# A change to a kernel

A Trainium2 kernel in raw Bass. Each change is traced through the code before it is run; then its result is given, and at the end why.

## The inputs

From the reference program:

~~~python
D_MODEL = 1024
BATCH = 1
SEQ = 512
DEPTH = 2
N_BRANCHES = 4
BRANCH_WIDTH = D_MODEL // 4
HEAD_DIM = 64
N_HEADS = BRANCH_WIDTH // HEAD_DIM
HGRN_CHUNK = 64
IDX_HEADS = 8
IDX_DIM = 32
TOPK_MAX = 256
Q_BLOCK = 128
ROPE_THETA = 10000.0
RWKV_W_LORA = 32
RWKV_A_LORA = 32
RWKV_V_LORA = 32
RWKV_G_LORA = 64
RWKV_COLS = 3 * BRANCH_WIDTH + RWKV_W_LORA + RWKV_A_LORA + RWKV_G_LORA
D_FF = 4 * D_MODEL
NORM_EPS = 1e-6
RWKV_GN_EPS = 64e-5
MASK_VALUE = -1e30
COL_SIZES = (
    BRANCH_WIDTH, BRANCH_WIDTH, BRANCH_WIDTH, BRANCH_WIDTH,
    BRANCH_WIDTH, BRANCH_WIDTH, BRANCH_WIDTH,
    IDX_HEADS * IDX_DIM, IDX_DIM, IDX_HEADS,
    RWKV_COLS,
    BRANCH_WIDTH, BRANCH_WIDTH, BRANCH_WIDTH, N_HEADS,
    N_BRANCHES * D_MODEL,
)
IN_COLS = sum(COL_SIZES)
kernel_name = 'hybrid_gated_hgrn2_dsa_rwkv7_fox'
F32 = jnp.float32
_drawn_inputs = setup_inputs
def setup_inputs(seed: int = 0) -> dict:
    key = jax.random.key(seed)
    ks = jax.random.split(key, 32)
    W = BRANCH_WIDTH
    def nrm(k, shape, scale):
        return scale * jax.random.normal(k, shape, F32)
    def gain(k, n):
        return 1.0 + nrm(k, (DEPTH, n), 0.02)
    return {
        'x': nrm(ks[0], (BATCH, SEQ, D_MODEL), 1.0),
        'norm_mix_pre': gain(ks[1], D_MODEL),
        'norm_mix_post': gain(ks[2], D_MODEL),
        'norm_mlp_pre': gain(ks[3], D_MODEL),
        'norm_mlp_post': gain(ks[4], D_MODEL),
        'w_in': nrm(ks[5], (DEPTH, D_MODEL, IN_COLS), D_MODEL ** -0.5),
        'w_branch': nrm(ks[6], (DEPTH, N_BRANCHES, W, D_MODEL), W ** -0.5),
        'w_out': nrm(ks[7], (DEPTH, D_MODEL, D_MODEL), D_MODEL ** -0.5),
        'hgrn_lb_logits': nrm(ks[8], (DEPTH, W), 1.0),
        'hgrn_norm_w': gain(ks[9], HEAD_DIM),
        'fox_f_bias': 2.0 + nrm(ks[10], (DEPTH, N_HEADS), 0.5),
        'rwkv_mu': jax.random.uniform(ks[11], (DEPTH, RWKV_COLS), F32),
        'rwkv_w0': -3.0 + nrm(ks[12], (DEPTH, W), 1.0),
        'rwkv_w2': nrm(ks[13], (DEPTH, RWKV_W_LORA, W), 0.5 * RWKV_W_LORA ** -0.5),
        'rwkv_a0': nrm(ks[14], (DEPTH, W), 0.5),
        'rwkv_a2': nrm(ks[15], (DEPTH, RWKV_A_LORA, W), RWKV_A_LORA ** -0.5),
        'rwkv_g2': nrm(ks[16], (DEPTH, RWKV_G_LORA, W), RWKV_G_LORA ** -0.5),
        'rwkv_k_k': 0.85 + nrm(ks[17], (DEPTH, W), 0.05),
        'rwkv_k_a': 1.0 + nrm(ks[18], (DEPTH, W), 0.05),
        'rwkv_r_k': nrm(ks[19], (DEPTH, N_HEADS, HEAD_DIM), 0.1),
        'rwkv_ln_w': gain(ks[20], W),
        'rwkv_ln_b': nrm(ks[21], (DEPTH, W), 0.02),
        'rwkv_v0': nrm(ks[22], (DEPTH - 1, W), 0.5),
        'rwkv_v1': nrm(ks[23], (DEPTH - 1, W, RWKV_V_LORA), W ** -0.5),
        'rwkv_v2': nrm(ks[24], (DEPTH - 1, RWKV_V_LORA, W), RWKV_V_LORA ** -0.5),
        'w_up': nrm(ks[25], (DEPTH, D_MODEL, D_FF), D_MODEL ** -0.5),
        'w_down': nrm(ks[26], (DEPTH, D_FF, D_MODEL), D_FF ** -0.5),
    }
def setup_inputs(seed=0):
    import zlib
    import numpy as np
    out = dict(_drawn_inputs(seed))
    spreads = {}
    factors = {'norm_mlp_pre': 2.72,
     'norm_mlp_post': 2.907,
     'hgrn_norm_w': 13.517,
     'rwkv_ln_w': 19.107,
     'rwkv_ln_b': 18.539,
     'norm_mix_post': 2.749,
     'fox_f_bias': 5.521,
     'rwkv_r_k': 4.058}
    for name, (base, spread) in spreads.items():
        noise = np.random.default_rng([zlib.crc32(name.encode()), seed]).standard_normal(out[name].shape)
        drawn = base * np.exp(spread * noise) if base else spread * noise
        out[name] = jnp.asarray(drawn.astype(out[name].dtype))
    for name, factor in factors.items():
        out[name] = (out[name] * factor).astype(out[name].dtype)
    return out
~~~

## The kernel

This version passes the check below. Parts that the changes do not touch are left out, as marked.

~~~python
import numpy as np
import concourse.bass as bass
from concourse import mybir
from contextlib import ExitStack
LAYERS, T, D = 2, 512, 1024
P = 128
KT = D // P
W = D // 4
HD = 64
H = W // HD
NT = T // P
FT = W // P
IH, IDIM, TOPK = 8, 32, min(256, T // 4)
QUARTERS = 4
EPS, GN_EPS = 1e-6, 64e-5
NEG = -8e30
TAKEN = -3e38
# ... lines 18 to 31 left out
RAW = ("af", "aq", "ag", "ai")
# ... lines 33 to 40 left out
DENSE = [(name, i) + UNIT[name] for name, i0, i1 in ORDER for i in range(i0, i1)]
MLP0 = len(DENSE)
BANK0 = -MLP0 % 4
INDEX = {(n, i): k for k, (n, i, _, _) in enumerate(DENSE)}
TAKEN_BY = {e: [sum(x[3] == e for x in DENSE[:k + 1]) for k in range(MLP0)] for e in ("act", "dve")}
# ... lines 46 to 65 left out
SLOT = [slot_of(c) for c in range(CHUNKS)]
# ... lines 67 to 76 left out
def schedule():
    reach, taken, gated = {}, {}, {}
    at = 0
    def place(key, steps, limit):
        nonlocal at
        at = max(at, min(at + steps, END[INDEX[limit]]))
        reach[key], taken[key], gated[key] = at, at - TAKE_LAG, at - GATE_LAG
# ... lines 84 to 86 left out
        at = max(at, end)
# ... lines 88 to 90 left out
    for lv in range(8):
        place(("a_level", lv), FILL["a_level"][lv], ("cl", 0))
    for c in range(NT + 1):
        place(("a_keys", c), FILL["a_keys"], ("cl", 0))
    for c in range(NT):
        place(("a_chunk", c), FILL["a_chunk"], ("cl", 0))
    for i in range(2):
        place(("a_norm", i), FILL["a_norm"], ("cl", 0))
    all_of("B", ("bv", 1))
    for r in range(7):
        place(("b_rope", r), FILL["b_rope"][r], ("branch0", KT - 1))
    for i in range(3 * IH):
        place(("b_ix", i), FILL["b_ix"], ("branch0", KT - 1))
    for r in range(TOPK // 8):
        place(("b_topk", r), FILL["b_topk"][r // 8] + 2 * (r == TOPK // 8 - 1), ("gate1", 3))
    taken[("b_topk", TOPK // 8 - 1)] = at
    held = at
    for i in range(16):
        for n in range(2):
            place(("b_att", i, n), FILL["b_att"][n][i % 2], ("gate1", 3))
            taken[("b_att", i, n)] = held
    all_of("C", ("gate1", 3))
    place("c_start", FILL["c_start"], ("gate2", 2))
    for i in range(2):
        place(("c_prep", i), FILL["c_prep"][i], ("gate2", 2))
    for c in range(NT):
        for n in range(2):
            place(("c_mask", c, n), FILL["c_mask"], ("gate2", 2))
        for lv in range(1, 7):
            for n in range(2):
                place(("c_level", c, lv, n), FILL["c_level"][n], ("gate2", 2))
        for i in range(3):
            place(("c_out", c, i), FILL["c_out"][i], ("gate2", 2))
# ... lines 124 to 132 stand in the diff
            place(("d_att", i, n), FILL["d_att"][n], ("gate3", 3))
            taken[("d_att", i, n)] = held
    all_of("branches", ("branch3", KT - 1))
    all_of("rest", ("out", KT - 1))
    return reach, taken, gated
# ... lines 138 to 144 stand in the diff
                ("foxb", 1), ("mu", 7), ("w0", 2), ("a0", 2), ("kk", 2), ("ka", 2), ("rk", 2), ("lnw", 2),
                ("lnb", 2), ("v0", 2), ("flag", 1)):
    PC[name] = _n
    _n += n
# ... lines 149 to 151 left out
for name, n in (("ones", P), ("eps", 1), ("ident", P), ("blk", P), ("roth", P), ("roti", P), ("rep", P), ("reprot", P),
                ("cneg", P), ("slt", P), ("sle", P), ("sgt", P), ("sel", H), ("seg", T)):
# ... lines 154 to 157 left out
LEVELS = [2 ** i for i in range(7)]
def constants():
# ... lines 160 to 172 left out
    put("cneg", np.where(j > i, NEG, 0.0))
# ... lines 174 to 197 left out
    def at(self, layer, k):
        return self.handle, layer * self.per_layer + k
# ... lines 200 to 202 left out
def trunk_kernel(nc, x_in, wproj, wmerge, wrest, par_in, con_in, mask_in, rope_in, out):
# ... lines 204 to 206 left out
    MUL, ADD, SUB = ALU.mult, ALU.add, ALU.subtract
    ctx = ExitStack()
    with ctx:
# ... lines 210 to 212 left out
        def signal(name, per_layer):
            signals.append(Signal(ctx.enter_context(nc.semaphore(name)), name, per_layer))
            return signals[-1]
# ... lines 216 to 229 left out
        slab = sb("slab", [P, 20, FT * T])
# ... lines 231 to 250 left out
        col = sb("col", [P, 8, 8])
# ... lines 252 to 255 left out
        def S(i, half=None):
            v = slab[:, i, :].rearrange("p (t n) -> p t n", t=FT)
            return v if half is None else v[:, half, :]
        def C(name, lo=0, hi=P, n=P):
            return con[lo:hi, CC[name]:CC[name] + n]
        def pcol(name, i=0, lo=0, hi=P):
            return par[lo:hi, PC[name] + i:PC[name] + i + 1]
# ... lines 263 to 300 left out
        dense_done = signal("dense_done", UNITS)
        w_hi_done = signal("weights_hi_ready", CHUNKS)
        w_split = signal("weights_split", CHUNKS)
        act_took = signal("act_took_dense", ACT0)
        dve_took = signal("dve_took_dense", DVE0 + 16 * QUARTERS)
        relu_done = signal("relu_ready", 8 * QUARTERS)
        hid_hi = signal("hidden_hi_ready", 8 * QUARTERS)
        dve_step = signal("dve_step", 202)
        act_step = signal("act_step", 9)
        in_sq = signal("entry_squared", 2 * KT)
        entry_added = signal("entry_squares_added", 1)
        o_sq = signal("out_squared", KT + 4)
        d_sq = signal("down_squared", KT + 4)
        out_half = signal("out_first_half_done", 4)
        down_half = signal("down_first_half_done", 4)
# ... lines 316 to 368 left out
        at_pv = signal("attention_ready", 2 * NT)
        at_o = signal("attention_taken", 2 * NT)
        d_abs = signal("d_forget_logit_ready", 1)
        d_ln = signal("d_softplus_ready", 1)
# ... lines 373 to 379 stand in the diff
        c_kf = signal("c_key_factor_ready", 1)
        c_g = signal("c_gate_ready", 2)
        c_vh = signal("c_value_hidden_ready", 1)
# ... lines 383 to 426 left out
        def _(sp):
            def load(c, src):
                sp.dma_start(wload(SLOT[c]), src[:, :, 0:CH].rearrange("a p n -> (a p) n")).then_inc(w_arrived[SLOT[c]], 16)
# ... lines 430 to 485 left out
        def _(pe):
# ... lines 487 to 489 left out
            with pe.Fori(0, LAYERS) as L:
# ... lines 491 to 499 left out
                def begin(d):
# ... lines 501 to 510 left out
                    if d >= 4:
                        taker = DENSE[d - 4][3]
                        pe.wait_ge(*{"act": act_took, "dve": dve_took}[taker].at(L, TAKEN_BY[taker][d - 4]))
                def dense(place_):
                    for s_ in range(step[0], REACH[place_]):
                        d = sum(e <= s_ for e in END)
                        name, i, kind, _ = DENSE[d]
                        k = s_ - (END[d - 1] if d else 0)
                        c = CHUNK_OF[d]
                        src = u if name in RAW or name == "out" else hn
                        if k == 0:
                            begin(d)
                        if name == "bs":
                            pe.wait_ge(*h_norm.at(L, k + 1))
                        o_ = bank(d)
                        if kind == "tm":
                            tt = 2 * i + k // 4
                            pair = SLOT[c - i]
                            for k_ in (2 * (k % 4), 2 * (k % 4) + 1):
                                ins = product3(o_[:, (tt % 2) * W:(tt % 2 + 1) * W].rearrange("p (a n) -> p a n", a=2),
                                               [h[:, k_, tt * P:(tt + 1) * P] for h in src],
                                               [w[:, pair:pair + 2, k_ * P:(k_ + 1) * P] for w in wsp], k_ == 0, k_ == KT - 1)
                        elif kind == "br":
                            ins = product3(o_[:, :], weights(c, i % 4 * FT + k), [v[:, int(name[-1]) % 2, k, :] for v in y],
                                           k == 0, k == FT - 1)
                        else:
                            ins = product3(o_[:, :], weights(c, k), [v[:, k, :] for v in src], k == 0, k == KT - 1)
                        if s_ + 1 == END[d]:
                            ins.then_inc(*dense_done.up())
                    step[0] = REACH[place_]
                def enter():
                    for n in range(2):
                        for pair in range(2):
                            if n == 0:
                                pe.wait_ge(*w_split.at(L, 2 * pair + 2))
                            for k in range(KT):
# ... lines 547 to 552 left out
                                if (n, pair, k) == (1, 1, 3):
                                    pe.wait_ge(*entry_added.at(L, 1))
                                    mm(ps[5][:, :], C("ones"), xsq[:, 0, :]).then_inc(*sumsq.up())
# ... lines 556 to 561 left out
                def attention(which, q, k, v, pt):
                    base = 16 * which
                    def logits(p):
                        b, t = divmod(p, FT)
                        n = (b + 1) * P
                        if p:
                            pe.wait_ge(*at_mx.at(L, base + 2 * p))
                        last = which == 0
                        for side in range(2):
                            lo = side * HD
                            ins = mm(ps[4 + side][:, 0:n], q[lo:lo + HD, t, b * P:(b + 1) * P], k[lo:lo + HD, t, 0:n],
                                     start=True, stop=last)
                            if last:
                                ins.then_inc(*at_lg.up())
                        if not last:
                            for side in range(2):
                                mm(ps[4 + side][:, b * P:n], ident_r, cneg_r, start=False, stop=True).then_inc(*at_lg.up())
                    def transposed(i):
# ... lines 580 to 582 left out
                        for j in range(i // H + 1):
                            ins = pe.transpose(ps[6][:, j * P:(j + 1) * P], S(6 + i % 4 // 2, i % 2)[:, j * P:(j + 1) * P],
                                               C("ident"))
                        ins.then_inc(*at_tr.up())
                    def outputs(p):
                        b, t = divmod(p, FT)
                        pe.wait_ge(*at_pt.at(L, base + 2 * p + 2))
                        if t == 0 and (b >= 2 or which):
                            pe.wait_ge(*at_o.at(L, which * NT + b - 1))
                        o0 = b % 2 * 256 + t * P
                        for j in range(b + 1):
                            for side in range(2):
                                i, h = 2 * p + side, 2 * t + side
                                ins = mm(ps[7][side * HD:(side + 1) * HD, o0:o0 + P], v[:, j, h * HD:(h + 1) * HD],
                                         S(pt + i % 4 // 2, i % 2)[:, j * P:(j + 1) * P], start=j == 0, stop=j == b)
# ... lines 598 to 605 stand in the diff
                        dense(("bd"[which] + "_att", 2 * p, 1))
                        if p:
                            outputs(p - 1)
                        dense(("bd"[which] + "_att", 2 * p + 1, 0))
                        transposed(2 * p + 1)
                        dense(("bd"[which] + "_att", 2 * p + 1, 1))
                    if which == 0:
# ... lines 613 to 624 left out
                dense("A0")
                pe.wait_ge(once, ONCE)
                pe.wait_ge(*rstd_done.at(L, 1))
                for tt in range(NT):
                    ins = pe.transpose(ps[7][:, tt * P:(tt + 1) * P], rstd[:, tt * P:(tt + 1) * P], C("ident"))
                ins.then_inc(*rstd_tr.up())
                dense("A")
                pe.wait_ge(*rstd_col.at(L, 1))
                E, k_ = S(5), S(1)
                for lv in range(8):
                    dense(("a_level", lv))
# ... lines 636 to 667 left out
                pe.wait_ge(*act_took.at(L, TAKEN_BY["act"][INDEX[("ai", 1)]]))
# ... lines 669 to 688 left out
                dense(("a_norm", 0))
                pe.wait_ge(*a_sq.at(L, 2))
                for t in range(FT):
                    mm(ps[4 + t][:, :], C("blk"), S(19, t), start=True, stop=True).then_inc(*a_ss.up())
                dense(("a_norm", 1))
                dense("B")
                pe.wait_ge(*a_var.at(L, 1))
                pe.wait_ge(*act_took.at(L, TAKEN_BY["act"][INDEX[("bs", 0)]]))
                for tt in range(NT):
                    ins = pe.transpose(ps[7][:, tt * P:(tt + 1) * P], small[:, tt * P:(tt + 1) * P], C("ident"))
                ins.then_inc(*b_iwt.up())
                for r, (src, t, con_name) in enumerate(((8, 0, "roth"), (8, 1, "roth"), (9, 0, "roth"), (9, 1, "roth"),
# ... lines 701 to 703 left out
                    mm(ps[4 + r % 2][:, :], C(con_name), S(src, t), start=True, stop=True).then_inc(*b_rot.up())
                    dense(("b_rope", r))
                mm(ps[6][:, :], C("rep", 0, IDIM), small[0:IDIM, :], start=True, stop=True).then_inc(*b_rep.up())
                pe.wait_ge(*b_rope.at(L, 5))
                mm(ps[4][:, :], C("reprot", 0, IDIM), small[0:IDIM, :], start=True, stop=True).then_inc(*b_rot.up())
                dense(("b_rope", 6))
# ... lines 710 to 712 left out
                for b in range(1, NT):
                    for t in range(2):
                        if n_ix:
                            pe.wait_ge(*b_relu.at(L, n_ix))
                        for j in range(4):
                            lo = j * IDIM
                            mm(ps[4 + j][:, 0:(b + 1) * P], S(11)[lo:lo + IDIM, t, b * P:(b + 1) * P],
                               S(0, 1)[lo:lo + IDIM, 0:(b + 1) * P], start=True, stop=True).then_inc(*b_ix.up())
# ... lines 721 to 727 stand in the diff
                dense("C")
# ... lines 729 to 735 stand in the diff
                dense("c_start")
                pe.wait_ge(*at_o.at(L, NT))
                pe.wait_ge(*c_sg.at(L, 3))
                pe.wait_ge(*c_vhc.at(L, 1))
# ... lines 740 to 743 left out
                for t in range(FT):
                    pe.wait_ge(*c_sq.at(L, t + 1))
                    mm(ps[4 + t][:, :], C("blk"), S(5, t), start=True, stop=True).then_inc(*c_ss.up())
                dense(("c_prep", 0))
                for t in range(FT):
                    pe.wait_ge(*c_vgs.at(L, 2))
                    pe.wait_ge(*c_bsq.at(L, 1 + t))
                    mm(ps[6 + t][:, :], C("blk"), S(0, t), start=True, stop=True).then_inc(*c_ss.up())
                dense(("c_prep", 1))
                pe.wait_ge(*c_til.at(L, 1))
                n_tr = 0
                for src in (8, 5, 14):
                    for half in range(2):
                        if n_tr >= 4:
                            pe.wait_ge(*c_tru.at(L, n_tr - 3))
                        for cc in range(2):
                            for t in range(FT):
                                ins = pe.transpose(ps[4 + n_tr % 4][:, cc * 256 + t * P:cc * 256 + (t + 1) * P],
                                                   S(src)[:, t, (2 * half + cc) * P:(2 * half + cc + 1) * P], C("ident"))
# ... lines 763 to 859 left out
                for t in range(FT):
                    mm(ps[4 + t][:, :], C("blk"), S(3, t), start=True, stop=True).then_inc(*c_mean.up())
                dense(("c_norm", 0))
                for t in range(FT):
# ... lines 864 to 866 left out
                    mm(ps[6 + t][:, :], C("blk"), S(5, t), start=True, stop=True).then_inc(*c_var.up())
# ... lines 868 to 883 left out
                pe.wait_ge(*act_took.at(L, TAKEN_BY["act"][INDEX[("dv", 1)]]))
# ... lines 885 to 906 left out
                for n in range(2):
                    for m in range(4, KT):
# ... lines 909 to 915 left out
                        if (n, m) == (1, 4):
                            pe.wait_ge(*act_took.at(L, TAKEN_BY["act"][outs]))
                            pe.wait_ge(*o_total.at(L, 1))
                            half_sum(4, 0, True, True, tmp[:, 0, :])
                        elif (n, m) == (1, 7):
                            pe.wait_ge(*act_took.at(L, TAKEN_BY["act"][outs + 4]))
# ... lines 922 to 957 left out
                mm(ps[1][:, :], C("ones"), xsq[:, 0, :]).then_inc(*sumsq.up())
# ... lines 959 to 978 left out
        def _(act):
            fn = act.activation
            def link(ins, sig=act_step):
                ins.then_inc(*sig.up())
                act.wait_ge(*sig.at(L, sig.count))
# ... lines 984 to 990 left out
            for n in range(2):
                for m in range(KT):
                    act.wait_ge(x_tiles.handle, n * KT + m + 1)
                    fn(u[0][:, m, HALF[n]], x[:, m, HALF[n]], ACT.Copy, scale=pcol("pre", m)).then_inc(h_hi.handle, 1)
# ... lines 995 to 998 left out
            with act.Fori(0, LAYERS) as L:
# ... lines 1000 to 1024 left out
                place = [0]
                def gate_free(n, m):
                    g = n * 2 + m // 4 - 1
                    if g >= 0:
                        n_, m_ = g // 2, g % 2 * 4 + m % 4
                        if n_:
                            act.wait_ge(*merged.at(L, (n_ - 1) * KT + m_ + 1))
                        else:
                            act.wait_ge(*product.at(L, TAKEN_BY["dve"][INDEX[("branch0", m_)]]))
                split_at = [0]
                def take(place_):
                    take_steps(TAKEN_TO[place_], REACH[place_] - TAKE_LAG)
                def take_steps(steps, split_steps=0):
                    while place[0] < MLP0 and END[place[0]] <= steps:
# ... lines 1039 to 1041 left out
                        if by == "act":
# ... lines 1043 to 1049 left out
                            ins.then_inc(*act_took.up())
                        elif name in ("af", "ag"):
                            act.wait_ge(*dve_took.at(L, TAKEN_BY["dve"][d]))
# ... lines 1053 to 1056 left out
                        place[0] += 1
                        split_to(place[0])
# ... lines 1059 to 1069 left out
                def norm_rstd(total, done, b, cols=slice(0, T), **bias):
                    act.wait_ge(*sumsq.at(L, total))
                    link(fn(rstd[:, cols], ps[b][:, cols], ACT.Ln, scale=1.0 / D, **bias))
                    fn(rstd[:, cols], rstd[:, cols], ACT.Exp, scale=-0.5).then_inc(*rstd_done.up())
                    assert rstd_done.count == done
                def attention(which, pt):
                    base = 16 * which
                    def transposed(i):
# ... lines 1078 to 1081 left out
                        take(("bd"[which] + "_att", i, 1))
                    def exps(i):
                        n = (i // H + 1) * P
                        buf = S(6 + i % 4 // 2, i % 2)
                        act.wait_ge(*at_mx.at(L, base + i + 1))
                        fn(buf[:, 0:n], buf[:, 0:n], ACT.Exp, scale=-1.0, bias=col[:, 1, i % 4:i % 4 + 1],
# ... lines 1088 to 1099 stand in the diff
                            attn_out(which, p // FT - 1)
# ... lines 1101 to 1107 stand in the diff
                    take_steps(REACH[("bd"[which] + "_att", 15, 1)])
                    if which:
                        attn_out(which, NT - 1)
                def lora_taken(i_, b):
                    act.wait_ge(*c_lw.at(L, i_ + 1))
                    t = i_ % FT
                    fn(S(2 + i_ // FT, t), ps[b][:, :], ACT.Sigmoid, bias=pcol("w0" if i_ < FT else "a0", t)).then_inc(*c_sg.up())
                def attn_out(which, b):
                    act.wait_ge(*at_pv.at(L, which * NT + b + 1))
                    if b == 0 and which:
                        act.wait_ge(*dense_done.at(L, INDEX[("branch1", KT - 1)] + 1))
# ... lines 1119 to 1126 left out
                split_to(INDEX[("aq", 0)] + 1)
                norm_rstd(1, 1, 5, bias=C("eps", n=1))
                act.wait_ge(*lb_in.at(L, 1))
                fn(col[:, 7, 0:4], col[:, 6, 0:4], ACT.Exp).then_inc(*lb_exp.up())
                take_steps(END[INDEX[("aq", 0)]])
# ... lines 1132 to 1134 left out
                take("A0")
# ... lines 1136 to 1164 left out
                for c in range(NT):
                    act.wait_ge(*a_tr.at(L, c + 1))
                    fn(kh_[:, c, :], ps[4][:, 0:256], ACT.Copy).then_inc(*a_tr_used.up())
                    take(("a_keys", c + 1))
                for c in range(NT):
# ... lines 1170 to 1172 left out
                    take(("a_chunk", c))
# ... lines 1174 to 1176 left out
                take(("a_norm", 0))
# ... lines 1178 to 1181 left out
                take("B")
                take(("b_rope", 0))
# ... lines 1184 to 1186 left out
                for r in range(1, 7):
                    take(("b_rope", r))
                n_ix = 0
                for b in range(1, NT):
                    for j in range(IH):
                        n = (b + 1) * P
                        act.wait_ge(*b_ix.at(L, n_ix + 1))
                        if n_ix >= 2:
                            act.wait_ge(*b_acc.at(L, n_ix - 1))
# ... lines 1196 to 1202 stand in the diff
                act.wait_ge(*c_vh.at(L, 1))
                fn(S(11, 0)[0:32, :], ps[5][0:32, :], ACT.Copy).then_inc(*c_vhc.up())
                for t in range(FT):
                    fn(S(5, t), S(13, t), ACT.Square, scale=pcol("kk", t)).then_inc(*c_sq.up())
                for t in range(FT):
                    act.wait_ge(*c_vg.at(L, t + 1))
                    fn(S(6, t), ps[6 + t][:, :], ACT.Sigmoid, bias=pcol("v0", t)).then_inc(*c_vgs.up())
                take("C")
                for t in range(FT):
                    fn(S(4, t), S(13, t), ACT.Copy, scale=pcol("kk", t))
                act.wait_ge(*c_sg.at(L, 4))
                for t in range(FT):
                    ins = fn(S(0, t), S(3, t), ACT.Identity, scale=pcol("ka", t), bias=col[:, 5, 6 + t:7 + t])
# ... lines 1216 to 1222 left out
                fn(col[:, 3, :], col[:, 4, :], ACT.Exp, scale=-fade).then_inc(*c_exd.up())
                split_to(INDEX[("gate1", 4)] + 1)
# ... lines 1225 to 1228 left out
                take("c_start")
                take(("c_prep", 0))
                take(("c_prep", 1))
# ... lines 1232 to 1280 left out
                fn(s5, s5, ACT.Ln, bias=C("ones", SM_F, SM_F + H, 1)).then_inc(*d_ln.up())
# ... lines 1282 to 1290 left out
                def out_taken(m, n=None):
# ... lines 1292 to 1299 left out
                    if n != 0:
                        fn(mix[:, m, cols], b_, ACT.Copy).then_inc(*act_took.up())
# ... lines 1302 to 1337 left out
                def split_ahead(q, b, j, times):
                    c = MLP_CHUNK0 + 16 * b + j + AHEAD
                    s_ = SLOT[c]
                    act.wait_ge(w_arrived[s_], L * (16 * LOADS[s_]) + q * 64 + 16 * LOADED[c])
                    fn(wchunk(0, s_), wload(s_), ACT.Copy).then_inc(*w_hi_done.up(times))
# ... lines 1343 to 1392 left out
        def _(pool):
# ... lines 1394 to 1401 left out
            with pool.Fori(0, LAYERS) as L:
# ... lines 1403 to 1410 left out
                def add_square(squares, j, m):
# ... lines 1412 to 1414 left out
                    pool.tensor_tensor(rstd[:, :], rstd[:, :], tmp[:, m % 4, :], ADD).then_inc(*added.up())
                first_out = CHUNK_OF[INDEX[("out", 0)]]
                for c in range(AHEAD + 1, MLP_CHUNK0 + AHEAD + 1):
# ... lines 1418 to 1420 left out
                    for d in range(MLP0):
                        name, m, kind, _ = DENSE[d]
                        if kind == "br" and name != "branch0" and CHUNK_OF[d] == c - AHEAD - ((name, m // 4) == ("branch1", 0)):
                            pool.wait_ge(*product.at(L, TAKEN_BY["dve"][d]))
                            pool.tensor_tensor(acc[:, m, :], acc[:, m, :], tmp[:, m % 4, :], ADD).then_inc(*merged.up())
# ... lines 1426 to 1436 left out
                for j in range(16):
# ... lines 1438 to 1440 left out
                    if j < KT - 1:
                        if j:
                            pool.wait_ge(*xsummed.at(L, j))
                        pool.tensor_tensor(xsq[:, 0, :], xsq[:, 0, :], xsq[:, j + 1, :], ADD).then_inc(*xsummed.up())
        @block.vector
        def _(dve):
            tt, ts, stt = dve.tensor_tensor, dve.tensor_scalar, dve.scalar_tensor_tensor
            def link(ins, sig=dve_step):
                ins.then_inc(*sig.up())
                dve.wait_ge(*sig.at(L, sig.count))
            dve.wait_ge(cleared, 1)
            dve.wait_ge(par_first, 16)
            for i, (n, k0, k1) in enumerate(X_PARTS):
                dve.wait_ge(x_loaded[i], 16)
                dve.sem_inc(x_tiles.handle, k1 - k0)
                for m in range(k0, k1):
# ... lines 1457 to 1459 left out
                    for c in {(0, 0): (0,), (0, 7): (2,)}.get((n, m), ()):
# ... lines 1461 to 1463 left out
                        tt(wchunk(1, SLOT[c]), wload(SLOT[c]), wchunk(0, SLOT[c]).bitcast(f32), SUB).then_inc(w_split.handle, 1)
            dve.wait_ge(once, ONCE)
            dve.tensor_copy(ident_r, C("ident"))
            dve.tensor_copy(cneg_r, C("cneg"))
            dve.tensor_copy(sel_r, C("sel", n=H)).then_inc(tables_rounded, 1)
# ... lines 1469 to 1472 left out
            with dve.Fori(0, LAYERS) as L:
                def carry_wait():
                    dve.sem_inc(carrier, 1)
                def norm_raw(m):
                    if m >= 4:
                        dve.wait_ge(*h_norm.at(L, m - 3))
                    stt(tmp[:, m % 4, :], x[:, m, :], pcol("pre", m), rstd[:, :], MUL, MUL).then_inc(*h_raw.up())
                def norm_lo(m):
                    dve.wait_ge(*h_norm_hi.at(L, m + 1))
                    tt(hn[1][:, m, :], tmp[:, m % 4, :], hn[0][:, m, :].bitcast(f32), SUB).then_inc(*h_norm.up())
                def residual_enter(done, src, gain, part, split_gain, first, n, between={}):
# ... lines 1484 to 1486 left out
                    def scale(m):
                        stt(src[:, m, cols], src[:, m, cols], pcol(gain, m), rstd[:, cols], MUL, MUL).then_inc(*dve_step.up())
                        base[m] = dve_step.count
                    def add(m):
                        dve.wait_ge(*dve_step.at(L, base[m]))
                        tt(x[:, m, cols], x[:, m, cols], src[:, m, cols], ADD).then_inc(*x_tiles.up())
# ... lines 1493 to 1505 left out
                def split(src, hi, lo, sig):
                    link(dve.tensor_copy(hi, src))
                    tt(lo, src, hi.bitcast(f32), SUB).then_inc(*sig.up())
                place = [0]
                def gated(place_):
                    gated_to(GATED_TO[place_])
                def gated_to(steps):
                    while place[0] < MLP0 and END[place[0]] <= steps:
                        d = place[0]
                        name, m, kind, _ = DENSE[d]
                        if kind == "br":
                            n, g_ = int(name[-1]), tmp[:, m % 4, :]
                            dve.wait_ge(*dense_done.at(L, d + 1))
                            dve.wait_ge(*act_took.at(L, TAKEN_BY["act"][INDEX[(f"gate{n}", m)]]))
                            tt(g_ if n else acc[:, m, :], ps[(BANK0 + d) % 4][:, :], g_, MUL).then_inc(*product.up())
                            if n == 3 and m >= 2:
                                split_merged(m - 2)
                        place[0] += 1
# ... lines 1524 to 1547 left out
                tt(col[:, 6, 2:4], lb1, col[:, 5, 0:2], SUB).then_inc(*lb_in.up())
# ... lines 1549 to 1562 left out
                ts(slab[:, 2, :], slab[:, 2, :], 2.0 ** -63, None, ALU.max).then_inc(*a_prep.up())
# ... lines 1564 to 1568 left out
                for m in range(KT):
# ... lines 1570 to 1572 left out
                    if m == 3:
                        taken_raw("ag", 0)
                        dve.wait_ge(*a_ln.at(L, 1))
                        for t in range(FT):
                            carry_wait()
# ... lines 1578 to 1582 left out
                def exponents(n):
# ... lines 1584 to 1587 left out
                    tt(ee[:, :, 1, :], bb[:, :, 1, :], beta, SUB).then_inc(*a_diff.up())
# ... lines 1589 to 1599 left out
                for lv in range(8):
                    for c in range(NT):
                        dve.wait_ge(*a_sc.at(L, lv * NT + c + 1))
                        if lv == 0:
                            tt(heads(AT[c]), heads(ps[4 + c][:, :]), over_heads(C("ident")), MUL).then_inc(*a_sc_used.up())
                        else:
                            carry_wait()
                            n_ = LEVELS[lv - 1]
# ... lines 1608 to 1635 left out
                gated("B")
                dve.wait_ge(*act_took.at(L, TAKEN_BY["act"][INDEX[("bv", 1)]]))
                dve.wait_ge(*rope_in_.at(L, 16))
                r_ = 0
                for src, cs in ((S(8), 1), (S(9), 1), (S(11), 2)):
                    for t in range(FT):
                        dve.wait_ge(*b_rot.at(L, r_ + 1))
                        link(tt(S(0, 0), ps[4 + r_ % 2][:, :], S(cs, 1), MUL))
                        link(tt(src[:, t, :], src[:, t, :], S(cs, 0), MUL))
                        link(tt(src[:, t, :], src[:, t, :], S(0, 0), ADD), b_rope)
                        gated(("b_rope", r_))
# ... lines 1647 to 1651 left out
                link(tt(S(0, 1), S(0, 1), S(0, 0), ADD), b_rope)
                dve.wait_ge(*b_iwc.at(L, 1))
                def scores(b):
                    return S(4 + (b - 1) // 2, (b - 1) % 2)[:, 0:(b + 1) * P]
                n_ix = 0
                for b in range(1, NT):
                    n = (b + 1) * P
                    sc = scores(b)
                    for j in range(IH):
                        dve.wait_ge(*b_relu.at(L, n_ix + 1))
                        r9 = S(3, n_ix % 2)[:, 0:n]
                        if j == 0:
                            ins = ts(sc, r9, iw[:, b, j:j + 1], None, MUL)
                        else:
                            ins = stt(sc, r9, iw[:, b, j:j + 1], sc, MUL, ADD)
                        link(ins, b_acc)
# ... lines 1668 to 1702 stand in the diff
                        tb = slice(b * P, (b + 1) * P)
                        tt(y[1][:, 1, :, tb], ps[7][:, b % 2 * 256:b % 2 * 256 + 256].rearrange("p (t n) -> p t n", t=FT),
                           y[0][:, 1, :, tb].bitcast(f32), SUB).then_inc(*at_o.up())
                    def probs(i):
                        n = (i // H + 1) * P
                        buf = S(6 + i % 4 // 2, i % 2)[:, 0:n]
                        dve.wait_ge(*at_ex.at(L, base + i + 1))
                        link(dve.reciprocal(col[:, 6, i % 4:i % 4 + 1], col[:, 2, i % 4:i % 4 + 1]))
                        ts(buf, buf, col[:, 6, i % 4:i % 4 + 1], None, MUL).then_inc(*at_p.up())
                    def masked(i):
                        b, h = divmod(i, H)
                        n = (b + 1) * P
                        buf = S(6 + i % 4 // 2, i % 2)[:, 0:n]
                        dve.wait_ge(*at_lg.at(L, base + i + 1))
                        if i >= 4:
                            dve.wait_ge(*at_tr.at(L, base + i - 3))
                        carry_wait()
# ... lines 1720 to 1742 stand in the diff
                    link(dve.tensor_tensor_scan(S(1, t), con[:, CC["seg"]:CC["seg"] + T], S(2, t), 0.0, MUL, ADD))
                cc = slab[:, 1, :].rearrange("p (b n) -> p b n", n=P)
                mid = col[:, 0, :]
                end = col[:, 1, :]
                mid4 = mid.rearrange("p (t c) -> p t c", t=FT)
                fac4 = col[:, 4, :].rearrange("p (t c) -> p t c", t=FT)
                dve.tensor_copy(mid, cc[:, :, P // 2 - 1])
                link(dve.tensor_copy(end, cc[:, :, P - 1]))
                link(tt(cc, cc, mid[:, :, None].to_broadcast([P, FT * NT, P]), SUB))
                tt(slab[:, 2, :], slab[:, 1, :], slab[:, 2, :], SUB)
                link(tt(col[:, 4, :], end, mid, SUB))
                gated_to(REACH["c_start"])
                dve.wait_ge(*c_vgs.at(L, 2))
                link(tt(fac4[:, :, 0:NT - 1], fac4[:, :, 0:NT - 1], mid4[:, :, 1:NT], ADD))
                link(tt(slab[:, 7, :], v1st[:, :, :].rearrange("p t n -> p (t n)"), slab[:, 14, :], SUB))
                link(stt(slab[:, 7, :], slab[:, 6, :], pcol("flag"), slab[:, 7, :], MUL, MUL))
                link(tt(slab[:, 14, :], slab[:, 14, :], slab[:, 7, :], ADD), c_ex)
                dve.wait_ge(*c_ss.at(L, 2))
                for t in range(FT):
                    ins = ts(S(5, t), ps[4 + t][:, :], 1e-24, None, ALU.max)
# ... lines 1763 to 1765 left out
                for t in range(FT):
                    stt(S(0, t), S(12, t), pcol("rk", t), S(13, t), MUL, MUL).then_inc(*c_bsq.up())
                gated(("c_prep", 0))
# ... lines 1769 to 1773 left out
                stt(slab[:, 7, :], slab[:, 7, :], -1.0, slab[:, 4, :], MUL, MUL)
# ... lines 1775 to 1786 left out
                for c in range(NT):
# ... lines 1788 to 1790 left out
                    for i in range(6):
# ... lines 1792 to 1797 left out
                        else:
                            carry_wait()
# ... lines 1800 to 1803 left out
                        if i == 3:
                            dve.wait_ge(*c_mu.at(L, 6 * c + 2))
                            carry_wait()
                            dve.copy_predicated(heads(XT_), level(0, 0), heads(LTm)).then_inc(*c_x1.up())
                    for lv in range(1, 7):
                        dve.wait_ge(*c_pp.at(L, 6 * c + lv))
                        carry_wait()
# ... lines 1811 to 1825 left out
                    for t in range(FT):
                        ins = ts(st[:, t, :], st[:, t, :], col[:, 3, t * NT + c:t * NT + c + 1], None, MUL)
                    link(ins, c_st)
                    gated(("c_out", c, 2))
                dve.wait_ge(*c_mean.at(L, 2))
                for t in range(FT):
                    ins = stt(S(3, t), ps[4 + t][:, :], -1.0 / HD, S(3, t), MUL, ADD)
                link(ins, c_cen)
                dve.wait_ge(*c_var.at(L, 2))
                for t in range(FT):
                    ins = ts(S(5, t), ps[6 + t][:, :], 1.0 / HD, GN_EPS, MUL, ADD)
# ... lines 1837 to 1839 left out
                for t in range(FT):
                    ins = ts(S(3, t), S(3, t), pcol("lnw", t), pcol("lnb", t), MUL, ADD)
                link(ins)
                link(tt(slab[:, 3, :], slab[:, 3, :], slab[:, 0, :], ADD))
# ... lines 1844 to 1847 left out
                gated("D")
                dve.wait_ge(*dense_done.at(L, INDEX[("branch0", KT - 1)] + 1))
                split(S(3), y[0][:, 0, :, :], y[1][:, 0, :, :], y_ready)
                f_, t5, c5 = small[SM_F:SM_F + H, :], S(13, 0)[SM_F:SM_F + H, :], S(13, 1)[SM_F:SM_F + H, :]
                link(ts(f_, f_, pcol("foxb", 0, SM_F, SM_F + H), None, ADD))
                stt(t5, f_, -1.0, f_, MUL, ALU.max).then_inc(*d_abs.up())
                link(ts(f_, f_, 0.0, None, ALU.min))
                gated_to(END[INDEX[("branch2", 1)]])
                dve.wait_ge(*d_ln.at(L, 1))
                link(tt(t5, t5, f_, SUB))
                carry_wait()
# ... lines 1859 to 1865 stand in the diff
                split_merged(KT - 2)
                split_merged(KT - 1)
                def gather(total, n, k, sig):
                    return tt(total[:, HALF[n]], total[:, HALF[n]], tmp[:, k, HALF[n]], ADD).then_inc(*sig.up())
# ... lines 1870 to 1872 left out
                link(tt(t0[:, HALF[0]], t0[:, HALF[0]], rstd[:, HALF[0]], ADD))
                for k in range(1, 4):
                    dve.wait_ge(*o_sq.at(L, 5 + k))
                    gather(t0, 0, k, o_total if k == 3 else dve_step)
                    dve.wait_ge(*(o_total.at(L, 1) if k == 3 else dve_step.at(L, dve_step.count)))
                dve.wait_ge(*o_sq.at(L, 9))
                tt(t0[:, HALF[1]], t0[:, HALF[1]], rstd[:, HALF[1]], ADD).then_inc(*o_total.up())
# ... lines 1880 to 1886 left out
                carry_wait()
                def hidden(q, b, m, times):
# ... lines 1889 to 1894 left out
                    tt(u[1][:, m, :], r_, u[0][:, m, :].bitcast(f32), SUB).then_inc(*u_ready.up(times))
                def added_down(q, b, m, times):
                    dve.wait_ge(*dense_done.at(L, q * 16 + (MLP0 + 16 * b + 8 + m + 1)))
                    tt(acc[:, m, :], acc[:, m, :], ps[4 + m % 4][:, :], ADD).then_inc(*dve_took.up(times))
# ... lines 1899 to 1916 left out
                stt(v_, v_, EPS * D / P, v_, MUL, MUL).then_inc(*v_ready.up())
# ... lines 1918 to 1922 left out
                for k in range(4):
# ... lines 1924 to 1927 left out
                    dve.wait_ge(*(d_total.at(L, 1) if k == 3 else dve_step.at(L, dve_step.count)))
# ... lines 1929 to 2001 left out
~~~

## The check

Each version is built for the chip and then run in the instruction-level simulator with its race detector on. The run must end, and the outputs must be finite and agree with the reference within bounds. A version can fail by a data race, a semaphore race, a deadlock, NaN or inf, wrong values, a read of memory that it has not written, or a refusal by the build. The simulator fills memory that was never written with NaN and refuses most reads of bytes that still belong to an earlier tile.

## Change 1, to the kernel above

~~~diff
--- before.py
+++ after.py
@@ -124,9 +124,9 @@
     for i in range(2):
         place(("c_norm", i), FILL["c_norm"], ("dv", 1))
     all_of("D", ("gate2", 3))
-    for i in range(2):
-        place(("d_prep", i), FILL["d_prep"], ("gate3", 3))
-    taken[("d_prep", 1)] = at
+    for i in range(3):
+        place(("d_prep", i), FILL["d_prep"][i], ("gate3", 3))
+    taken[("d_prep", 2)] = at
     held = at
     for i in range(16):
         for n in range(2):
@@ -138,7 +138,7 @@
 TAKE_LAG, GATE_LAG = 4, 2
 FILL = {"a_level": (8, 8, 8, 8, 8, 8, 8, 8), "a_keys": 2, "a_chunk": 2, "a_norm": 4, "b_rope": (8, 4, 4, 3, 3, 3, 3), "b_ix": 1, "b_topk": (5, 6),
         "b_att": ((1, 1), (1, 0)), "c_start": 4, "c_prep": (16, 13), "c_mask": 1, "c_level": (1, 1), "c_out": (1, 1, 1), "c_norm": 4,
-        "d_prep": 20, "d_att": (1, 1)}
+        "d_prep": (20, 10, 10), "d_att": (1, 1)}
 REACH, TAKEN_TO, GATED_TO = schedule()
 PC, _n = {}, 0
 for name, n in (("pre", 8), ("post", 8), ("mpre", 8), ("mpost", 8), ("hgw", 1), ("lb0", 2), ("lb1", 2),
@@ -373,7 +373,7 @@
         d_c = signal("d_cumulated", 1)
         d_bc = signal("d_cumulated_broadcast", H)
         d_bcu = signal("d_broadcast_taken", H)
-        c_mix = signal("c_shifted", 4)
+        c_mix = signal("c_shifted", 7)
         c_act = signal("c_lora_hidden_ready", 1)
         c_lw = signal("c_lora_out_ready", 4)
         c_sg = signal("c_lora_out_taken", 4)
@@ -598,8 +598,14 @@
                         if t == FT - 1:
                             ins.then_inc(*at_pv.up())
                     logits(0)
+                    if which == 1:
+                        dense(("d_prep", 2))
+                    if which == 0:
+                        dense(("b_topk", TOPK // 8 - 3))
+                        logits(1)
+                        dense(("b_topk", TOPK // 8 - 1))
                     for p in range(8):
-                        if p + 1 < 8:
+                        if p + 1 < 8 and (which or p):
                             logits(p + 1)
                         dense(("bd"[which] + "_att", 2 * p, 0))
                         transposed(2 * p)
@@ -721,7 +727,6 @@
                         n_ix += 4
                         dense(("b_ix", n_ix - 1))
                 pe.wait_ge(*b_relu.at(L, n_ix))
-                dense(("b_topk", TOPK // 8 - 1))
                 attention(0, S(8), S(9), slab[:, 10, :].rearrange("p (c n) -> p c n", c=NT), 0)
                 pe.wait_ge(*at_pt.at(L, 16))
                 lora_out(2, 6)
@@ -729,7 +734,7 @@
                 pe.wait_ge(*c_sg.at(L, 1))
                 lora_out(3, 4)
                 pe.wait_ge(*c_sg.at(L, 2))
-                pe.wait_ge(*c_mix.at(L, 2))
+                pe.wait_ge(*c_mix.at(L, 3))
                 for t in range(FT):
                     ins = mm(ps[5][0:32, :], v1w[:, t, :], S(14, t), start=t == 0, stop=t == 1)
                 ins.then_inc(*c_vh.up())
@@ -1088,12 +1093,19 @@
                            accum_out=col[:, 2, i % 4:i % 4 + 1]).then_inc(*at_ex.up())
                     exps(0)
                     exps(1)
+                    if which == 1:
+                        take(("d_prep", 2))
+                    if which == 0:
+                        take(("b_topk", TOPK // 8 - 2))
+                        exps(2)
+                        exps(3)
+                        take(("b_topk", TOPK // 8 - 1))
                     for p in range(8):
                         transposed(2 * p)
-                        if p + 1 < 8:
+                        if p + 1 < 8 and (which or p):
                             exps(2 * p + 2)
                             exps(2 * p + 3)
-                        elif which == 0:
+                        elif p + 1 == 8 and which == 0:
                             act.wait_ge(*c_mix.at(L, 1))
                             fn(S(15, 0)[0:32, :], S(15, 0)[0:32, :], ACT.Tanh).then_inc(*c_act.up())
                         if p % FT == 0 and p:
@@ -1101,7 +1113,7 @@
                         transposed(2 * p + 1)
                     if which == 0:
                         fn(S(15, 0)[64:128, :], S(15, 0)[64:128, :], ACT.Sigmoid)
-                        act.wait_ge(*c_mix.at(L, 4))
+                        act.wait_ge(*c_mix.at(L, 7))
                         lora_taken(0, 4)
                         lora_taken(1, 5)
                         attn_out(which, NT - 1)
@@ -1196,7 +1208,7 @@
                         fn(S(3, n_ix % 2)[:, 0:n], ps[4 + j % 4][:, 0:n], ACT.Relu).then_inc(*b_relu.up())
                         n_ix += 1
                         take(("b_ix", n_ix - 1))
-                take(("b_topk", TOPK // 8 - 1))
+                take(("b_topk", TOPK // 8 - 3))
                 attention(0, 0)
                 lora_taken(2, 6)
                 lora_taken(3, 4)
@@ -1668,35 +1680,12 @@
                         n_ix += 1
                         gated(("b_ix", n_ix - 1))
                     link(tt(sc[:, b * P:n], sc[:, b * P:n], C("cneg"), ADD))
-                for r in range(TOPK // 8):
-                    for b in range(1, NT):
-                        n = (b + 1) * P
-                        sc = scores(b)
-                        carry_wait()
-                        ins = dve.max(col[:, b, :], sc)
-                    link(ins)
-                    gated_to(GATED_TO[("b_topk", r)] - 2)
-                    carry_wait()
-                    for b in range(1, NT):
-                        n = (b + 1) * P
-                        sc = scores(b)
-                        ins = dve.match_replace(sc, col[:, b, :], sc, TAKEN)
-                    link(ins)
-                    gated(("b_topk", r))
-                for b in range(1, NT):
-                    n = (b + 1) * P
-                    sc = scores(b)
-                    ins = ts(sc, sc, -2e38, NEG, ALU.is_gt, MUL)
-                link(ins)
-                def c_shift(i, s_, n_):
-                    src = S(s_)[:, 0:n_, :]
-                    dd = S(2)[:, 0:n_, :]
-                    tt(dd[:, :, 1:T], src[:, :, 0:T - 1], src[:, :, 1:T], SUB)
-                    link(ts(dd[:, :, 0:1], src[:, :, 0:1], -1.0, None, MUL))
-                    for t in range(n_):
-                        ins = stt(src[:, t, :], dd[:, t, :], pcol("mu", 2 * i + t), src[:, t, :], MUL, ADD)
-                    link(ins, c_mix)
-                def softmax(which, bias, between=()):
+                def c_shift(i, s_, t):
+                    src, dd = S(s_, t), S(2, t)
+                    tt(dd[:, 1:T], src[:, 0:T - 1], src[:, 1:T], SUB)
+                    link(ts(dd[:, 0:1], src[:, 0:1], -1.0, None, MUL))
+                    link(stt(src, dd, pcol("mu", 2 * i + t), src, MUL, ADD), c_mix)
+                def softmax(which, bias, between=(), around=None):
                     base = 16 * which
                     def out_lo(b):
                         dve.wait_ge(*y_hi.at(L, which * NT + b + 1))
@@ -1720,23 +1709,61 @@
                         dve.tensor_tensor_reduce(out=buf, in0=ps[4 + i % 2][:, 0:n], in1=bias(b, h, n), scale=-HD ** -0.5,
                                                  scalar=3e38, op0=ADD, op1=ALU.min, accum_out=col[:, 1, i % 4:i % 4 + 1])\
                             .then_inc(*at_mx.up())
-                    masked(0)
-                    masked(1)
+                    if around:
+                        around(masked, probs)
+                    else:
+                        masked(0)
+                        masked(1)
+                        gated(("d_prep", 1))
                     for p in range(8):
                         for i in (2 * p, 2 * p + 1):
-                            probs(i)
-                        if p + 1 < 8:
+                            if i >= 4 or not around:
+                                probs(i)
+                        if p + 1 < 8 and (p or not around):
                             masked(2 * p + 2)
                             masked(2 * p + 3)
                         for i in (2 * p, 2 * p + 1):
                             gated(("bd"[which] + "_att", i, 1))
                         if p < len(between):
+                            if p == 0:
+                                dve.wait_ge(*act_took.at(L, TAKEN_BY["act"][INDEX[("cl", 0)]]))
                             c_shift(*between[p])
                         if p % FT == 0 and p:
                             out_lo(p // FT - 1)
                     out_lo(NT - 1)
-                dve.wait_ge(*act_took.at(L, TAKEN_BY["act"][INDEX[("cl", 0)]]))
-                softmax(0, lambda b, h, n: C("cneg") if b == 0 else scores(b), ((3, 15, 1), (2, 14, 2), (1, 13, 2), (0, 12, 2)))
+                def top_k(masked, probs):
+                    top = {1: col[:, 0, :], 2: col[:, 3, :], 3: col[:, 4, :]}
+                    for r in range(TOPK // 8):
+                        if r == TOPK // 8 - 3:
+                            masked(0)
+                            masked(1)
+                        elif r == TOPK // 8 - 1:
+                            probs(0)
+                            probs(1)
+                            masked(2)
+                            masked(3)
+                        for b in range(1, NT):
+                            n = (b + 1) * P
+                            sc = scores(b)
+                            carry_wait()
+                            ins = dve.max(top[b], sc)
+                        link(ins)
+                        gated_to(GATED_TO[("b_topk", r)] - 2)
+                        carry_wait()
+                        for b in range(1, NT):
+                            n = (b + 1) * P
+                            sc = scores(b)
+                            ins = dve.match_replace(sc, top[b], sc, TAKEN)
+                        link(ins)
+                        gated(("b_topk", r))
+                    probs(2)
+                    probs(3)
+                    for b in range(1, NT):
+                        n = (b + 1) * P
+                        sc = scores(b)
+                        ins = ts(sc, sc, -2e38, NEG, ALU.is_gt, MUL)
+                    link(ins)
+                softmax(0, lambda b, h, n: C("cneg") if b == 0 else scores(b), ((3, 15, 0),) + tuple((i, 12 + i, t) for i in (2, 1, 0) for t in range(FT)), top_k)
                 dve.wait_ge(*c_sg.at(L, 2))
                 for t in range(FT):
                     carry_wait()
@@ -1859,7 +1886,6 @@
                 link(dve.tensor_tensor_scan(c5, C("ones", SM_F, SM_F + H, P)[:, 0:1].to_broadcast([H, T]), t5, 0.0, MUL, ADD))
                 split(c5, *(v[SM_F:SM_F + H, :] for v in cum), d_c)
                 gated(("d_prep", 0))
-                gated(("d_prep", 1))
                 dve.wait_ge(*d_bcu.at(L, H))
                 softmax(1, lambda b, h, n: S(14 + h // 2, h % 2)[:, 0:n])
                 gated("branches")
~~~

### Trace

1. Hunks in order.
- `schedule`: `d_prep` goes from two places to three; `taken[("d_prep", 2)] = at`.
- `FILL["d_prep"]`: 20 becomes `(20, 10, 10)`.
- Semaphore `c_mix`: per-layer total 4 becomes 7.
- PE `attention`: for `which == 0`, `dense` to top-k rounds 13 and 15 around an early `logits(1)`; for `which == 1`, `dense(("d_prep", 2))`. Banks `ps[4]`, `ps[5]`.
- PE: the `dense` before attention 0 is removed.
- PE: the `c_mix` wait before the `v1w` product goes from 2 to 3.
- ACT `attention`: takes for rounds 14 and 15 around `exps(2)`, `exps(3)`; takes for `d_prep` 2; the Tanh branch condition changes.
- ACT: the `c_mix` wait goes from 4 to 7.
- ACT: the take before attention 0 goes to round 13.
- DVE: top-k moves into `top_k`, with columns 0, 3, 4 of `col`; `c_shift` handles one half per call; `softmax` gains `around`; `between` has seven entries; the `cl` wait moves to `p == 0`.
- DVE: `gated(("d_prep", 1))` moves behind `masked(1)`.

2. Scheduling. `TOPK = min(256, 128) = 128`, so there are 16 rounds and the named ones are 13, 14 and 15. `d_prep` keeps 40 steps in total. `FILL["d_prep"][i]` indexes a tuple of three for i = 0, 1, 2. This closes.

3. Does the early attention touch top-k memory? `scores(b)` lies in S(4,0), S(4,1), S(5,0). `masked(0..3)` writes S(6,0), S(6,1), S(7,0), S(7,1). With b = 0 the bias is `C("cneg")`, so no score is needed. Transposed probabilities go to slots 0 and 1, and the relu buffers are in slot 3. No slot overlaps.

4. Does `col` collide? The old `col[:, b, :]` used columns 1 to 3. Now `masked` writes column 1, the Exp accumulator column 2, and `probs` column 6, while `top` is columns 0, 3, 4. These are disjoint. Columns 0, 3 and 4 are rewritten in phase C, after the rounds on DVE. This closes on the printed lines.

5. Can the early attention deadlock? PE issues `logits(0)`, runs dense to round 13, then `logits(1)` waits for `at_mx` base + 2. DVE meets `masked(0)` and `masked(1)` at the top of r = 13, after `gated(("b_topk", 12))`, whose dense steps lie within PE's reach of round 13. So PE passes. ACT has taken to round 13, waits for `at_mx` 1 and 2, and performs `exps(0)`, `exps(1)`. It then takes to round 14 before `exps(2)`, which waits for `at_mx` 3. DVE gives that at r = 15, after gating round 14 and after `probs(0)`, `probs(1)`, which need `at_ex` 1 and 2. Those have been given. No cycle shows.

6. Counts of the softmax. With `around`, `masked` runs 4 times early, then at p = 1..6 for i = 4..15: 16 in all. `probs` runs 4 times early and 12 times for i >= 4: 16. PE runs `logits(0)`, `logits(1)`, then p = 1..6 gives 2..7: 8 pairs. ACT runs `exps` 0..3, then 4..15. The totals of `at_lg`, `at_mx`, `at_ex`, `at_p` stay as before. At p = 7 the condition `p + 1 == 8 and which == 0` still gives Tanh; at p = 0 with `which == 0` it is now skipped, as required.

7. `c_shift`. The seven calls are (3,15,0), (2,14,0), (2,14,1), (1,13,0), (1,13,1), (0,12,0), (0,12,1), at p = 0..6. `mu` indices are 6, 4, 5, 2, 3, 0, 1, all within the seven columns. Tanh needs call 1 (`c_mix` 1), the `v1w` product needs calls 1 to 3 (`c_mix` 3), and ACT's wait for 7 covers all. `link(..., c_mix)` runs seven times, equal to the new total.

8. Which other semaphore does `c_shift` raise? The line `link(ts(dd[:, 0:1], src[:, 0:1], -1.0, None, MUL))` has no second argument, so `def link(ins, sig=dve_step)` makes it raise `dve_step`. The old body had one such link per call and four calls: 4 increments. The new body has one per call and seven calls: 7 increments. That is three more per layer.

9. Does another hunk take three `dve_step` increments away? Top-k before: two links per round, 16 rounds, and one after, 33. In `top_k`: `link(ins)` after the max loop, `link(ins)` after the replace loop, and one at the end, again 33; all stand outside the `b` loops. `probs` has one link on the reciprocal, 16 calls per softmax before and after. `masked` and `gated` links are unaltered, and the moved `d_prep` gate only changes where `split_merged` runs, not how often. The net change is +3.

10. Is the declared total raised? `dve_step = signal("dve_step", 202)` stands in the starting kernel and no hunk edits it. Does 202 matter? `at` returns `layer * self.per_layer + k`, so the passing kernel with two layers depends on 202 being the true tally. The body now makes 205.

11. Effect if the program reaches the simulator. In layer 0 all waits match. On entering layer 1 the semaphore holds 205, while a wait for tally k asks for 202 + k. The first link asks for 203 and passes at once; each later one passes three increments early. The Trainium skill's VectorE page states that the drain between instructions does not make a same-engine read after write safe: a tail can be stale without a semaphore. So in `c_shift`, `stt` could read `dd` with its producers unordered: a data race in the second layer. Other dependent links lose their order too.

12. Would the fault be met earlier? Each signal is kept by `signals.append(Signal(..., name, per_layer))`; `name` is stored beside the total, and `.up(times)` tallies increments of inner loops, even for `dve_took.up(times)`. The kernel also asserts a tally in the open: `assert rstd_done.count == done`. This bookkeeping has the form of a tally compared with `per_layer` while the kernel is built. The comparison itself would be in left-out lines and cannot be quoted; the mismatch of 205 against 202 is what the printed lines prove.

13. Remaining place: `d_prep`. PE runs `logits(0)` for `which == 1` and then dense to `d_prep` 2. DVE gates `d_prep` 1 after `masked(1)`, which needs only `logits(0)`. ACT takes to `d_prep` 2 after `exps(1)`. No cycle shows.

14. Weighing. The reordered top-k, the columns of `col` and the `c_mix` waits hold. The certain fault is `dve_step`: three more increments per layer than its declared 202. It cannot pass in either form. The earliest place to meet it is the signal tally at build, which the stored names, totals and `times` point to; if the build goes through, layer 1 shows a data race on DVE. The forecast is a refusal at build, with the data race as the alternative.

Verdict before the run: the build refuses it (chance of passing: 4 in 100).

### Result

The version failed with a data race.

~~~text
RaceCondition: Single-core race (core 0)
READ(slab) without proper synchronization with prior op WRITE(slab) which is DVE instruction #886, but this READ is only synchronized with DVE instructions through #883.
Prior Instruction I-14926 : DVE TensorTensor wait:S[entry_squared]>=R[DVE_tmp_14923] out=[dt.float32@slab_set:[[20480, 128], [1, 512]]] in=[dt.float32@slab_set:[[20480, 128], [1, 512]], dt.float32@slab_set+512:[[20480, 128], [1, 512]]] op=AluOpType.add  update:S[dve_step]++1
Current Instruction I-14937 : DVE TensorTensor wait:S[entry_squared]>=R[DVE_tmp_14934] out=[dt.float32@slab_set:[[20480, 128], [1, 512]]] in=[dt.float32@slab_set:[[20480, 128], [1, 512]], dt.float32@slab_set+1024:[[20480, 128], [1, 512]]] op=AluOpType.add  update:S[dve_step]++1
~~~

## Trying a fix

Steps 8, 10 and 11 found this: dve_step rises 205 times a layer against a declared 202, so layer 1 waits stand three short. The message agrees: the read of slab needs DVE instruction #886, and it is synchronized with DVE instructions only through #883.

~~~diff
--- before.py
+++ after.py
@@ -306,5 +306,5 @@
         relu_done = signal("relu_ready", 8 * QUARTERS)
         hid_hi = signal("hidden_hi_ready", 8 * QUARTERS)
-        dve_step = signal("dve_step", 202)
+        dve_step = signal("dve_step", 205)
         act_step = signal("act_step", 9)
         in_sq = signal("entry_squared", 2 * KT)
~~~

With 205 declared, a wait in layer 1 asks for 205 + k, which is what the semaphore holds after tally k, so each link again orders its own producer. No instruction moves and no memory is added. The remaining risk is a second fault that this one hid, such as a race in the reordered top-k or attention, or a left-out tally; the counts of c_mix and the softmax semaphores agree. Chance of passing: 84 in 100.

The patched version passed the check.

The pass confirms that the declared total was the fault and that no second one stood behind it in this check; the patched version was not run on a chip. The patch cures the fault: it restores the order that the links were written to give, adds none beyond it, and gives up no overlap and no part of the change. The reordered top-k and the halved `c_shift` stay. The printed lines show no other place to mend.

## Why change 1 failed

The deciding rule is code arithmetic: `at` returns `layer * self.per_layer + k`, so a wait in layer 1 is exact only when the declared total equals the increments that one layer makes. Before the change 202 was that count, and the same waits protected these lines.

A chip is likely harmed: the Trainium skill's VectorE page says the drain does not make a same-engine read after write safe, and measures a `[P,1]` statistic read stale as the next scalar operand. `probs` has that pattern with `col[:, 6, ...]`. No chip run was made.

The trace in hindsight. Steps 8 to 11 found the cause and the mechanism; step 12 went wrong. It took `signals.append(Signal(..., name, per_layer))` and `assert rstd_done.count == done` for a sign that every tally is compared with its total at build. That assertion tests one count, of `rstd_done`, against an argument inside `norm_rstd`. Nothing printed compares `dve_step.count` with 202, and the message shows that the program was built and reached the race detector. Step 12's statement that `.up(times)` tallies inner loops was not shown either.

Step 9 said that the moved `d_prep` gate only changes where `split_merged` runs. The printed `gated_to` calls `split_merged` only for `branch3`, and what it does for every branch is a product that raises `product`. Step 9's count of `dve_step` stands, and the pass with 205 agrees with it.

The printed code supported only the arithmetic of `at` and the early waits, so step 14 should have put step 11's data race first. Step 11 gave `c_shift` as one example and said that other links lose their order too; the detector named two additions that wait on `entry_squared`, likely the entry sums.

The reordered top-k, `col` and `c_mix`, which the trace closed, stand in the patched version.

To carry over. When a change alters how many times one layer raises a semaphore, also through a helper's default argument, recount that semaphore against its declared per-layer total. If the total is too small, expect early waits in the next layer; if it is too large, a wait there can ask for a count that never comes. Predict a build refusal only where a printed check compares that tally.
